# A change to a kernel

A Trainium2 kernel in raw Bass. Each change is traced through the code before it is run; then its result is given, and at the end why.

## The inputs

From the reference program:

~~~python
D_MODEL = 4096
BATCH = 1
SEQ = 256
DEPTH = 1
D_MIX = D_MODEL
MLSTM_WIDTH = D_MIX // 2
MLSTM_HEADS = 4
MLSTM_V_DIM = MLSTM_WIDTH // MLSTM_HEADS
MLSTM_QK_DIM = MLSTM_V_DIM // 2
MLSTM_QK_WIDTH = MLSTM_HEADS * MLSTM_QK_DIM
MLSTM_CHUNK = 64
CONV_WIDTH = 4
NSA_WIDTH = D_MIX - MLSTM_WIDTH
NSA_HEAD_DIM = 128
NSA_HEADS = NSA_WIDTH // NSA_HEAD_DIM
NSA_KV_GROUPS = 4
NSA_HPG = NSA_HEADS // NSA_KV_GROUPS
NSA_KV_WIDTH = NSA_KV_GROUPS * NSA_HEAD_DIM
CMP_BLOCK = 32
CMP_STRIDE = 16
SLC_BLOCK = 64
SLC_TOP_N = 16
WINDOW = 512
QUERY_BLOCK = 64
FORCE_BONUS = 1000.0
REL_BUCKETS = 32
REL_MAX_EXACT = REL_BUCKETS // 2
REL_MAX_DISTANCE = 1024
RMS_EPS = 1e-6
NEG_LOGIT = -1e30
SPLIT_SIZES = (
    MLSTM_QK_WIDTH, MLSTM_QK_WIDTH, MLSTM_WIDTH, MLSTM_WIDTH, MLSTM_WIDTH,
    MLSTM_HEADS, MLSTM_HEADS,
    NSA_WIDTH,
    NSA_KV_WIDTH, NSA_KV_WIDTH,
    NSA_KV_WIDTH, NSA_KV_WIDTH,
    NSA_KV_WIDTH, NSA_KV_WIDTH,
    3 * NSA_HEADS,
    NSA_WIDTH,
)
def setup_inputs(seed: int = 0) -> dict:
    key = jax.random.key(seed)
    ks = jax.random.split(key, 16)
    nrm = jax.random.normal
    f32 = jnp.float32
    return {
        "x": nrm(ks[0], (BATCH, SEQ, D_MODEL), f32),
        "norm_gain": 1.0 + 0.02 * nrm(ks[1], (D_MODEL,), f32),
        "w_in": nrm(ks[2], (D_MODEL, IN_COLS), f32) * D_MODEL ** -0.5,
        "w_conv": nrm(ks[3], (CONV_WIDTH, 2 * MLSTM_QK_WIDTH), f32) * CONV_WIDTH ** -0.5,
        "b_igate": 0.1 * nrm(ks[4], (MLSTM_HEADS,), f32),
        "b_fgate": 3.0 + 0.5 * nrm(ks[5], (MLSTM_HEADS,), f32),
        "mlstm_norm_gain": 1.0 + 0.02 * nrm(ks[6], (MLSTM_WIDTH,), f32),
        "cmp_k_pos": 0.1 * nrm(ks[7], (CMP_BLOCK, NSA_HEAD_DIM), f32),
        "cmp_k_w1": nrm(ks[8], (CMP_BLOCK, NSA_HEAD_DIM, NSA_HEAD_DIM), f32) * (CMP_BLOCK * NSA_HEAD_DIM) ** -0.5,
        "cmp_k_w2": nrm(ks[9], (NSA_HEAD_DIM, NSA_HEAD_DIM), f32) * NSA_HEAD_DIM ** -0.5,
        "cmp_v_pos": 0.1 * nrm(ks[10], (CMP_BLOCK, NSA_HEAD_DIM), f32),
        "cmp_v_w1": nrm(ks[11], (CMP_BLOCK, NSA_HEAD_DIM, NSA_HEAD_DIM), f32) * (CMP_BLOCK * NSA_HEAD_DIM) ** -0.5,
        "cmp_v_w2": nrm(ks[12], (NSA_HEAD_DIM, NSA_HEAD_DIM), f32) * NSA_HEAD_DIM ** -0.5,
        "rel_bias": 0.5 * nrm(ks[13], (REL_BUCKETS, NSA_HEADS), f32),
        "w_out": nrm(ks[14], (D_MIX, D_MODEL), f32) * D_MIX ** -0.5,
        "final_norm_gain": 1.0 + 0.02 * nrm(ks[15], (D_MODEL,), f32),
    }
def setup_inputs(seed=0):
    import zlib
    import numpy as np
    out = dict(_drawn_inputs(seed))
    spreads = {}
    factors = {'norm_gain': 3.787,
     'b_igate': 8.0,
     'mlstm_norm_gain': 7.184,
     'cmp_k_pos': 8.0,
     'cmp_k_w1': 2.716,
     'cmp_k_w2': 2.771,
     'cmp_v_pos': 5.289,
     'final_norm_gain': 2.826}
    for name, (base, spread) in spreads.items():
        noise = np.random.default_rng([zlib.crc32(name.encode()), seed]).standard_normal(out[name].shape)
        drawn = base * np.exp(spread * noise) if base else spread * noise
        out[name] = jnp.asarray(drawn.astype(out[name].dtype))
    for name, factor in factors.items():
        out[name] = (out[name] * factor).astype(out[name].dtype)
    return out
~~~

## The kernel

This version passes the check below. Parts that the changes do not touch are left out, as marked.

~~~python
import math
from contextlib import ExitStack
from dataclasses import dataclass
from typing import Any
import numpy as np
import concourse.bass as bass
from concourse import mybir
F32 = mybir.dt.float32
F32R = mybir.dt.float32r
ALU = mybir.AluOpType
ACT = mybir.ActivationFunctionType
AX = mybir.AxisListType.X
P = 128
T = 256
TT = T // P
D = 4096
KT_IN = D // P
BW = 512
PAIRS = KT_IN // 2
# ... lines 20 to 37 left out
B_KV, B_Q0, B_NSA, B_MLSTM, B_OUT = 0, 6, 7, 15, 30
N_OUT = D // BW
SMALL_PAIRS, CMP_PAIRS = 4, 4
EXTRA = SMALL_PAIRS + 2 * CMP_PAIRS
SMALL_K = KT_IN // SMALL_PAIRS
CMP_PL = CMP_S // CMP_PAIRS
MIXED = 2
def mixed_block():
    steps, extras = [], list(range(EXTRA))
    for c in range(PAIRS):
        if c % 2 == 1 or c >= 2 * SMALL_PAIRS:
            steps.append((extras.pop(0), None))
        steps.append((None, c))
    assert not extras
    return [(MIXED * PAIRS + j, *step) for j, step in enumerate(steps)]
# ... lines 53 to 61 left out
MIX_EARLY, MIX_LATE = PAIRS - 2, 11
MIX_TAIL, MIX_TURN = (10, 14, 18, 22, 26, 28, 31, 31), 1
MIX_M = PAIRS // 2
# ... lines 65 to 74 stand in the diff
    return tuple((c, h) for c in order for h in range(2))
def gates_in_turn(order):
    last = order[-2:]
    return interleaved(order[:-2]) + tuple((c, h) for h in range(2) for c in last)
# ... lines 79 to 86 left out
class Two:
    start: Any
    index: Any
    base: Any
    quads: int
    steps: tuple
    own: tuple
    shared: list
    s: tuple
    t: tuple
    def few(self, r):
        return self.steps[r][0] < self.quads
    def before(self, r):
        return self.base + self.within(r)
    def within(self, r):
        return sum(self.few(i) for i in range(0, r)) // 2
    def after(self):
        return self.base + self.quads
    def touches(self, r, h, t):
        c, block = self.steps[r]
        if self.few(r):
            return block == 0 and (h, t) != (1, 1)
        return block == h
    def opens(self, r, h, t):
        return not any(self.touches(i, h, t) for i in range(r))
    def closes(self, r, h, t):
        return not any(self.touches(i, h, t) for i in range(r + 1, len(self.steps)))
    def last(self, h):
        return max(r for r in range(len(self.steps)) if self.touches(r, h, 0))
# ... lines 116 to 133 left out
    return next(j for j, (_, _, last) in enumerate(BATCHES) if u <= last)
# ... lines 135 to 147 left out
def hybrid_layer(nc, x, x_cols_first, w_all, final_norm_gain,
                 consts, early_consts, toe_bias, s_lo_kept, out):
    ctx = ExitStack()
    with ctx:
        def sb(name, cols, dt=F32, parts=P):
            return ctx.enter_context(nc.sbuf_tensor(name, [parts, cols], dt))
        def sem(name):
            return ctx.enter_context(nc.semaphore(name))
        def by_head(name, n=HEADS_M):
            return sb(name, TT * n)[:, :].rearrange("p (a n) -> p a n", a=TT)
        def align(n, offset=0):
# ... lines 159 to 173 left out
        gained_x = nc.alloc_sbuf_tensor_at("gained_x", [P, KT_IN + KT_IN * T], F32,
                                           offset=gain_start)[:, :]
# ... lines 176 to 184 left out
        KIB = 1024
        arena_start = (nc.sbuf_base + 31) // 32 * 32
        sb("arena", (33 + 58) * KIB // 4 + KIB // 16)
        def at(name, kib, cols, dt=F32, parts=P):
            return nc.alloc_sbuf_tensor_at(name, [parts, cols], dt,
                                           offset=arena_start + int(kib * KIB))
        wide = at("wide", 0, TT * D)
        x_nat = wide[:, :].rearrange("p (a d) -> p a d", a=TT)
        mix_t = wide[:, 0:D].rearrange("p (k t) -> p k t", t=T)
        mix_m = wide[:, D:2 * D].rearrange("p (a c) -> p a c", a=TT)
        res = x_nat
# ... lines 196 to 201 left out
        Z = 33
# ... lines 203 to 209 left out
        q_hi, q_lo = [at(n, Z + 32 + 4 * i, HPG * T, F32R)[:, :].rearrange(
            "p (h t) -> p h t", t=T) for i, n in enumerate(("q_hi", "q_lo"))]
# ... lines 212 to 214 left out
        pt_hi, pt_lo = [at(n, Z + 48.25 + 4 * i, 1024, F32R) for i, n in enumerate(("pt_hi", "pt_lo"))]
# ... lines 216 to 221 left out
        qk_hi, qk_lo = [at(n, Z + 34.25 + 4 * i, 4 * T, F32R)[:, :].rearrange(
            "p (c t) -> p c t", t=T) for i, n in enumerate(("qk_hi", "qk_lo"))]
        mv_hi, mv_lo = [at(n, Z + 42.25 + 4 * i, TT * BW, F32R)[:, :].rearrange(
            "p (a c) -> p a c", a=TT) for i, n in enumerate(("mv_hi", "mv_lo"))]
        neg_m = at("neg_m", Z + 18, HEADS_M * T)[:, :].rearrange("p (h t) -> p h t", t=T)
        neg_m_diag = at("neg_m_diag", Z + 22, HEADS_M * T)[:, :].rearrange(
            "p (h t) -> p h t", t=T)
# ... lines 229 to 249 stand in the diff
                     [at("kv_10", Z + 40, BW), at("kv_11", Z + 24, BW)]]
        m_s_lo = forms("m_s_lo", Z + 30.25, F32R)
        m_t_hi, m_t_lo = [at(n, Z + 42.25 + 8 * i, 4 * BW, F32R)
                          for i, n in enumerate(("m_t_hi", "m_t_lo"))]
# ... lines 254 to 262 stand in the diff
        hid_n = at("hid_n", Z + 43, 2 * 2 * P, parts=ROWS)
        small_c = at("small_c", Z + 46, T, parts=2 * N_SMALL)
        hid = at("hid", Z + 40, 2 * 64)
# ... lines 266 to 299 left out
        acc = [[bank("acc_a0"), bank("acc_a1")], [bank("acc_b0"), bank("acc_b1")]]
        bxy = ctx.enter_context(nc.psum_tensor("bank_xy", [P, 1024], F32))
        bx, by = bxy[:, 0:512], bxy[:, 512:1024]
        bz, bv = bank("bank_z"), bank("bank_v")
# ... lines 304 to 306 left out
        def kv_two():
            return Two(KV0, 0, 0, len(SEVEN), interleaved(ORDER), ([by, bz], acc[1]),
                       [acc[0][0], acc[0][1], bx, bv], (kv_s_hi, kv_s_lo),
                       (kv_t_hi, kv_t_lo, kv_t_raw))
        per_head = len(SEVEN) + FEW_V
        def gates_two(h):
            return Two(4 * h * PAIRS + M0, 2 * h + 1, per_head * h + len(SEVEN), len(SEVEN),
                       gates_in_turn(ORDER_M), (acc[0], acc[1]), [bx, by, bz, bv],
                       (kv_s_hi, m_s_lo), (m_t_hi, m_t_lo, m_t_raw))
        def keys_two(h):
            return Two(4 * h * PAIRS + (M0 + TWO_STEPS), 2 * h + 2, per_head * h + 2 * len(SEVEN),
# ... lines 318 to 329 stand in the diff
            return t[:, 0:512].rearrange("p (b s) -> p b s", b=2)
        def compressed_keys():
            return by[:, 0:GROUPS * NP16].rearrange("p (g n) -> p g n", n=NP16).unsqueeze(1
                ).broadcast_to([P, 2, GROUPS, NP16])
        def logit_tiles(t):
            if t:
                return bxy[:, :].rearrange("p (j c) -> p j c", j=2)[:, :, NP16:NP16 + T]
            return bx[:, 0:2 * (NP16 + P)].rearrange("p (j c) -> p j c", j=2)[:, :, NP16:]
        def transposed_tiles(u):
            _, t = UNIT_ORDER[u]
            if t:
                return bz[:, :].rearrange("p (q c) -> p q c", c=P)
            return halves(bz)[:, :, 0:P]
# ... lines 343 to 421 left out
        kv_s_raw_done = sem("kv_s_raw_done")
# ... lines 423 to 426 left out
        s_lo_in = sem("s_lo_in")
        keys_scaled = sem("keys_scaled")
# ... lines 429 to 435 stand in the diff
        t13_hi = sem("t13_hi")
        t13_lo = sem("t13_lo")
# ... lines 438 to 441 left out
        two_sums_done = sem("two_sums_done")
        seven_free = sem("seven_free")
        eight_free = sem("eight_free")
# ... lines 445 to 455 left out
        TWO0 = (B_OUT + 1) * PAIRS + EXTRA
# ... lines 457 to 473 left out
        def _(sp):
# ... lines 475 to 527 left out
            for t in range(TT):
                for i in range(4):
# ... lines 530 to 536 left out
                    sp.dma_start(y_dram[:, t, cols], res[:, t, cols]).then_inc(stored, 16)
            sp.wait_ge(stored, 2 * 4 * 16)
        @block.tensor
        def _(pe):
# ... lines 541 to 730 left out
            def wait_for(free):
                for sem_, value in free:
                    pe.wait_ge(sem_, value)
            def eight(w, r, own_free=None, full=False):
# ... lines 735 to 737 left out
                for t in range(TT):
                    if own_free is not None and w.opens(r, h, t):
                        wait_for([own_free[h][t]])
                    for k in range(2):
# ... lines 742 to 744 left out
                        last = passes(w.own[h][t][:, :],
# ... lines 746 to 751 left out
            def seven(w, r, shared_free=(), sums_free=(), own_free=None):
                s, c, n = r % RING, w.steps[r][0], w.before(r)
                own, shared = w.own, w.shared
                first, final = w.within(r) == 0, w.within(r) + 1 == w.quads
                (sum_hi, sum_lo), (weights_hi, weights_lo, _) = w.s, w.t
# ... lines 757 to 763 stand in the diff
                def w_sum(i):
                    return [m[:, i * BW:(i + 1) * BW] for m in (weights_hi, weights_lo)]
                def into_own(h, t, a, b):
                    if own_free is not None and w.opens(r, h, t):
                        wait_for([own_free[h][t]])
                    return passes(own[h][t][:, :], a, b, w.opens(r, h, t), w.closes(r, h, t))
# ... lines 770 to 772 left out
                passes(shared[P1][:, :], x_tile(0, 0), w_tile(0, 0), first, final)
# ... lines 774 to 777 left out
                passes(shared[P5][:, :], x_sum(S1), w_sum(0), first, final)
                passes(shared[P7][:, :], x_sum(S3), w_sum(1), first, final)
                pe.wait_ge(lo_done, w.start + (r + 2))
                into_own(1, 0, x_sum(S4), w_tile(1, 1)).then_inc(pe_used, 1)
                pe.wait_ge(t24_lo, n + 1)
                into_own(0, 1, x_tile(1, 1), w_sum(2))
                passes(shared[P6][:, :], x_sum(S2), w_sum(3), first, final).then_inc(t_used, 1)
            def two(w, shared_free=(), sums_free=(), own_free=None, full=False, pieces={}):
                for r, (c, h) in enumerate(w.steps):
                    for piece in pieces.get(r, ()):
                        piece()
                    if not w.few(r):
                        eight(w, r, own_free, full)
                    elif h == 0:
                        seven(w, r, shared_free, sums_free, own_free)
# ... lines 793 to 907 left out
            def gates(h):
                two(gates_two(h), (), ((hm_done, h + 1), (s_lo_in, h * 16 + 16)),
                    own_blocks(4 * h + B_MLSTM), True, head_pieces(h))
            def keys(h):
                w = keys_two(h)
                two(w, ((seven_free, w.index),), (), own_blocks(4 * h + (B_MLSTM + 2)), True,
                    {CONV_KEYS: [lambda: conv_columns(h + 1, ((seven_free, w.index + 1),
                                                              (keys_scaled, h + 1)))]})
            def mix_columns(c):
                if c == MIX_M:
                    pe.wait_ge(seven_free, out_two(0).index)
# ... lines 919 to 922 left out
                for k in range(2):
                    for t in range(TT):
# ... lines 925 to 930 stand in the diff
                gates(h)
                keys(h)
            gates(HEADS_M - 1)
            for c in range(PAIRS):
                if MIX_TURN <= c < MIX_TURN + MIX_EARLY - MIX_M:
                    mix_columns(MIX_M + c - MIX_TURN)
                if MIX_LATE <= c < MIX_LATE + PAIRS - MIX_EARLY:
# ... lines 938 to 953 stand in the diff
                for c in range(PAIRS - RING, PAIRS):
                    if t == 0:
                        pe.wait_ge(lo_done, (N_OUT - 1 + B_OUT) * PAIRS + (c + extra + 1))
# ... lines 957 to 963 left out
        def _(act):
# ... lines 965 to 970 left out
            def split_small(s):
                cols = slice(s * 2 * BW, s * 2 * BW + SMALL_K * N_SMALL)
                act.activation(small_parts(w_hi, s)[:, :, 0, :], w_raw[:, cols].rearrange(
                    "p (k n) -> p k n", n=N_SMALL), ACT.Copy).then_inc(hi_done, 1)
            def split(q, s, turn):
# ... lines 976 to 982 left out
                act.activation(w_hi[:, cols], w_raw[:, cols], ACT.Copy).then_inc(hi_done, 1)
            def slot(b, c):
                n = c + LOOKAHEAD + extra
                split(b * PAIRS + n, n % RING,
                      b * (PAIRS // RING * LOADED) + LOADED * (n // RING + 1))
# ... lines 988 to 1001 left out
            def transposed(event, dst):
                act.wait_ge(tr_done, event + 1)
                act.activation(dst(0), tiles(bv[:, :]), ACT.Copy)
                act.activation(dst(1), tiles(bx[:, :]), ACT.Copy).then_inc(tr_hi, 1)
            def staged_values(b, dst):
                act.wait_ge(acc1_free, b + 1)
                act.wait_ge(acc0_free, b + 1)
                act.activation(dst, stage[:, :, :], ACT.Copy).then_inc(v_split_hi, 1)
# ... lines 1010 to 1020 left out
            def mix_hi(c):
                w = gates_two(HEADS_M - 1)
                act.wait_ge(pe_used, w.start + w.steps.index((c, 1)) + 1)
                if c < MIX_M:
                    act.wait_ge(az_free, GROUPS + 1)
                    act.activation(lhs_hi[:, 2 * c:2 * c + 2, :], mix_t[:, 2 * c:2 * c + 2, :],
                                   ACT.Copy).then_inc(ht_hi, 1)
# ... lines 1028 to 1035 left out
            act.activation(w_hi[:, 0:BW], w_raw[:, 0:BW], ACT.Copy).then_inc(half_hi, 1)
            act.wait_ge(w_loaded[0], LOADED)
            act.activation(w_hi[:, BW:2 * BW], w_raw[:, BW:2 * BW], ACT.Copy).then_inc(hi_done, 1)
            first_hi(1)
            act.wait_ge(second_half_in, 16)
            act.activation(w_hi[:, 2 * BW:3 * BW], w_raw[:, 2 * BW:3 * BW], ACT.Copy).then_inc(second_half_hi, 1)
            act.wait_ge(w_loaded[1], LOADED)
            act.activation(w_hi[:, 3 * BW:4 * BW], w_raw[:, 3 * BW:4 * BW], ACT.Copy).then_inc(hi_done, 1)
# ... lines 1044 to 1055 left out
            act.activation(spare[:, 2:3], gain_t[:, 0:1], ACT.Copy).then_inc(pre_act, 1)
# ... lines 1057 to 1077 left out
            def compressed_hi():
# ... lines 1079 to 1081 left out
                act.activation(vc[0:N_CMP, :], bz[0:N_CMP, :], ACT.Copy).then_inc(pre_act, 1)
# ... lines 1083 to 1094 left out
            def split_seven(w, r, sums_free=None):
                q, n = w.start + r, w.before(r)
                s = r % RING
                sum_hi, _, sum_raw = w.t
                act.wait_ge(pe_used, q - RING + 1)
                act.wait_ge(w_loaded[s], loads(w, r))
                cols = slice(2 * s * BW, (2 * s + 2) * BW)
                act.activation(w_hi[:, cols], w_raw[:, cols], ACT.Copy).then_inc(hi_done, 1)
                act.wait_ge(t13_raw, n + 1)
                if sums_free is not None and w.within(r) == 0:
                    act.wait_ge(*sums_free)
                if not isinstance(n, int) or n:
                    act.wait_ge(t_used, n)
                act.activation(sum_hi[:, 0:2 * BW], sum_raw[:, 0:2 * BW], ACT.Copy).then_inc(t13_hi, 1)
                act.wait_ge(pe_used, q - RING + 2)
                act.wait_ge(w_loaded[s + 1], loads(w, r))
                cols = slice((2 * s + 3) * BW, (2 * s + 4) * BW)
                act.activation(w_hi[:, cols], w_raw[:, cols], ACT.Copy).then_inc(hi_done, 1)
                act.wait_ge(lo_done, q + 1)
                act.activation(sum_hi[:, 2 * BW:].rearrange("p (i c) -> p i c", i=2),
                               sum_raw[:, :].rearrange("p (i c) -> p i c", i=3)[:, 0:3:2, :],
                               ACT.Copy).then_inc(t24_hi, 1)
            def copy_x1(w, dst):
                act.wait_ge(t_used, w.after())
                act.activation(dst, w.shared[P1][:, :], ACT.Copy).then_inc(x1_copied, 1)
# ... lines 1120 to 1128 left out
            def kv_sums_hi(f):
                act.wait_ge(kv_s_raw_done, SUM_ORDER.index(f) + 1)
                act.activation(kv_s_hi[:, f], kv_s_raw[:, f], ACT.Copy).then_inc(kv_s_hi_done, 1)
# ... lines 1132 to 1160 left out
            def group_pieces(g, last):
# ... lines 1162 to 1181 left out
                def outputs(j):
# ... lines 1183 to 1185 left out
                    act.activation(mix_t[:, bass.ds(g * HPG + heads[0], n), t * P:(t + 1) * P],
                                   bv[:, 0:n * P].rearrange("p (h t) -> p h t", t=P),
                                   ACT.Copy).then_inc(o_done, 1)
# ... lines 1189 to 1229 left out
            def head_pieces(h):
                b = 4 * h + B_MLSTM
                def conv_inputs():
                    act.wait_ge(tr_done, h + (T_MQK + 1))
                    last_tap(1)
                    act.activation(conv_in[:, 0:2, 3:PADT], tiles(bv[:, :]),
                                   ACT.Copy).then_inc(tr_hi, 1)
# ... lines 1237 to 1254 left out
                def qk_hi_part():
                    act.wait_ge(qk_done, h + 1)
                    act.activation(qk_hi[:, :, :], qk[:, :, :], ACT.Copy).then_inc(qk_hi_done, 1)
                def sw_hi_part():
                    act.wait_ge(sw_done, h + 1)
                    act.activation(sw_hi[:, :], sw[:, :], ACT.Copy).then_inc(sw_hi_done, 1)
# ... lines 1261 to 1307 left out
            def gates(h, late={}, behind=None):
                found = head_pieces(h)[0]
                for c, more in late.items():
                    found.setdefault(c, []).extend(more)
# ... lines 1312 to 1318 left out
            act.activation(m_shared[1][0], acc[1][0][:, :], ACT.Copy).then_inc(acc0_free, 1)
            with act.Fori(0, HEADS_M - 1) as h:
                gates(h, behind=keys_two(h))
# ... lines 1322 to 1328 stand in the diff
            def fetch_residual(n, i):
                act.dma_start(xres[:, i], x_cols[:, :, bass.ds(n * BW, BW)]).then_inc(xr_in[i], 16)
            def square(t, n):
                return act.activation(squared[:, :], res[:, t, n * BW:(n + 1) * BW], ACT.Square,
# ... lines 1333 to 1337 left out
                square(1, n).then_inc(sq_done, 1)
            for c in range(PAIRS):
                if MIX_TURN <= c < MIX_TURN + MIX_EARLY - MIX_M:
# ... lines 1341 to 1351 stand in the diff
            def residuals(p):
                for i in range(2):
                    fetch_residual(2 * p + 1 + i, i)
            def two_pieces(r):
                p, r = divmod(r, TWO_STEPS)
# ... lines 1357 to 1360 left out
                elif r == 6:
                    act.wait_ge(eight_free, p)
                    squares(2 * p - 1)
                    if p < TWOS:
                        act.wait_ge(seven_free, out_two(p).index)
                        residuals(p)
                    else:
# ... lines 1368 to 1374 stand in the diff
                                      .broadcast_to([P, D])).then_inc(gf_in, 16)
            for r in range(LOOKAHEAD, TWOS * TWO_STEPS + PAIRS):
                w, i = two_step(r)
                two_pieces(r)
                if r >= TWOS * TWO_STEPS or not w.few(i):
                    q = TWO0 + r
                    split(q, q % RING, LOADED * (q // RING + 1))
                elif w.steps[i][1] == 0:
                    split_seven(w, i)
# ... lines 1384 to 1388 left out
            for i in (1, 3):
                cols = slice(i * Y_COLS, min((i + 1) * Y_COLS, LAST))
                act.activation(res[:, 0, cols], res[:, 0, cols], ACT.Copy,
# ... lines 1392 to 1396 left out
        def _(dve):
# ... lines 1398 to 1403 left out
            def lo_small(s):
                cols = slice(s * 2 * BW, s * 2 * BW + SMALL_K * N_SMALL)
                dve.tensor_tensor(small_parts(w_hi, s)[:, :, 1, :], w_raw[:, cols].rearrange(
                    "p (k n) -> p k n", n=N_SMALL), small_parts(w_hi, s)[:, :, 0, :].bitcast(F32),
                    ALU.subtract).then_inc(lo_done, 1)
            def lo(q, s):
# ... lines 1410 to 1414 left out
                dve.tensor_tensor(w_lo[:, cols], w_raw[:, cols], w_hi[:, cols].bitcast(F32),
                                  ALU.subtract).then_inc(lo_done, 1)
            def slot(b, c):
                n = c + LOOKAHEAD + extra
                lo(b * PAIRS + n, n % RING)
# ... lines 1420 to 1439 left out
            def two(m, lead):
                return (lambda i: lead(m[0])[:, 2 * i:2 * i + 2, 0:T],
                        lambda i: lead(m[1])[:, 2 * i:2 * i + 2, 0:T])
# ... lines 1443 to 1486 left out
            dve.tensor_tensor(w_lo[:, 0:BW], w_raw[:, 0:BW], w_hi[:, 0:BW].bitcast(F32),
                              ALU.subtract).then_inc(half_lo, 1)
            dve.wait_ge(hi_done, 1)
            dve.tensor_tensor(w_lo[:, BW:2 * BW], w_raw[:, BW:2 * BW],
                              w_hi[:, BW:2 * BW].bitcast(F32), ALU.subtract).then_inc(lo_done, 1)
# ... lines 1492 to 1501 left out
            dve.tensor_reduce(ss[:, :], ss8[:, :, :], AX, ALU.add).then_inc(pre_dve, 1)
# ... lines 1503 to 1515 left out
            def hidden_columns():
                dve.wait_ge(pe_used, (MIXED + 1) * PAIRS + EXTRA)
                dve.tensor_copy(small_c[:, :], by[0:2 * N_SMALL, 0:T]).then_inc(small_up, 1)
# ... lines 1519 to 1566 left out
            def decay_columns():
                dve.wait_ge(pre_pe, 3)
                link(dve.tensor_copy(f_cum[:, :, :], bx[:, 0:8].rearrange("p (a h) -> p a h", a=TT)))
                dve.tensor_tensor(a_col[:, :, :], small[:, :, 0:HEADS_M], f_cum[:, :, :],
                                  ALU.subtract).then_inc(pre_dve, 1)
                dve.wait_ge(pre_act, 6)
                dve.tensor_tensor(k_lo[:, :, :, 0:NP16], compressed_keys(),
                                  k_hi[:, :, :, 0:NP16].bitcast(F32), ALU.subtract)
                link(dve.tensor_tensor(vc[2 * STACK:STACKED, :], bz[0:N_CMP, :],
                                       vc[0:N_CMP, :].bitcast(F32), ALU.subtract))
            def running_maximum():
                dve.wait_ge(pre_pe, 4)
                link(dve.tensor_copy(a_row[:, :], bx[0:4, 128:128 + T]))
                dve.tensor_tensor_scan(m_row[:, :], a_row[:, :], a_row[:, :], 0.0, ALU.max,
                                       ALU.max).then_inc(pre_dve, 1)
            def stabiliser():
                dve.wait_ge(pre_pe, 5)
                m = bx[:, 8:16].rearrange("p (a h) -> p a h", a=TT)
# ... lines 1585 to 1599 stand in the diff
                pair = slice(2 * c, 2 * c + 2)
                dve.tensor_tensor(kv_x[:, pair, :], lhs_hi[:, pair, :].bitcast(F32),
# ... lines 1602 to 1608 stand in the diff
                                         ALU.subtract)
                if f == SUM_ORDER[-1]:
                    last.then_inc(kv_s_lo_done, 1)
            for j, (q, _, _) in enumerate(mixed_block()):
                q += LOOKAHEAD
                lo(q, q % RING)
                if j == 4:
                    transposed(T_CV, *two(cin[1], by_group))
                elif j in range(6, 18, 2):
                    kv_input((j - 6) // 2)
                elif j in range(18, 26, 2):
                    kv_sum(SUM_ORDER[(j - 18) // 2])
# ... lines 1621 to 1623 left out
            stream(3, {3: [lambda: transposed(T_SK, *two((k_hi, k_lo), lambda m: m[:, 0, :, NP16:]))],
                       0: [hidden_columns], 2: [small_columns], 5: [hidden], 7: [sigmoids],
                       8: [lambda: kv_sum_lo(SUM_ORDER[0])], 10: [lambda: kv_sum_lo(SUM_ORDER[1])],
                       11: [lambda: kv_sum_lo(SUM_ORDER[2])], 13: [lambda: kv_sum_lo(SUM_ORDER[3])],
# ... lines 1628 to 1630 left out
            def lo_seven(w, r):
                q, n = w.start + r, w.before(r)
                s = r % RING
                sum_hi, sum_lo, sum_raw = w.t
                def tile(h, k, i=1):
                    return w_raw[:, (2 * (s + h) + k) * BW:(2 * (s + h) + k + i) * BW]
                def weights_lo(h, k, n_tiles):
                    cols = slice((2 * (s + h) + k) * BW, (2 * (s + h) + k + n_tiles) * BW)
                    return dve.tensor_tensor(w_lo[:, cols], w_raw[:, cols], w_hi[:, cols].bitcast(F32),
                                             ALU.subtract)
                sums = sum_raw[:, :].rearrange("p (i c) -> p i c", i=3)
                for h in range(2):
                    dve.wait_ge(w_loaded[s + h], loads(w, r))
                if not isinstance(n, int) or n:
                    dve.wait_ge(t24_lo, n)
                dve.tensor_tensor(sums[:, 0:2, :], tile(1, 0, 2).rearrange("p (i c) -> p i c", i=2),
                                  w_raw[:, 2 * s * BW:(2 * s + 4) * BW].rearrange(
                                      "p (i c) -> p i c", i=2)[:, :, 0:BW], ALU.subtract
                                  ).then_inc(t13_raw, 1)
                dve.wait_ge(t13_raw, n + 1)
                dve.tensor_tensor(sums[:, 2, :], sums[:, 1, :], tile(0, 0), ALU.add
                                  ).then_inc(t2_raw, 1)
                dve.wait_ge(hi_done, q + 1)
                weights_lo(0, 0, 2).then_inc(a_lo_done, 1)
                dve.wait_ge(t13_hi, n + 1)
                dve.tensor_tensor(sum_lo[:, 0:2 * BW], sum_raw[:, 0:2 * BW],
                                  sum_hi[:, 0:2 * BW].bitcast(F32), ALU.subtract).then_inc(t13_lo, 1)
                dve.wait_ge(t13_lo, n + 1)
                dve.wait_ge(t2_raw, n + 1)
                dve.tensor_tensor(sums[:, 0, :], tile(0, 1), sums[:, 2, :], ALU.subtract
                                  ).then_inc(lo_done, 1)
                dve.wait_ge(hi_done, q + 2)
                weights_lo(1, 1, 1).then_inc(lo_done, 1)
                dve.wait_ge(t24_hi, n + 1)
                dve.tensor_tensor(sum_lo[:, 2 * BW:].rearrange("p (i c) -> p i c", i=2), sums[:, 0:3:2, :],
                                  sum_hi[:, 2 * BW:].bitcast(F32).rearrange("p (i c) -> p i c", i=2),
                                  ALU.subtract).then_inc(t24_lo, 1)
            def shared_products(w, into, part):
                (p1, u), (w_, v) = (into[0][0], into[1][0]), (into[0][1], into[1][1])
                x = w.shared
                if part == 0:
                    dve.wait_ge(x1_copied, w.index + 1)
                else:
                    dve.wait_ge(two_sums_done, w.index * 3 + part)
                dst, a, b, done = ((u, x[P6], p1, two_sums_done), (w_, x[P7], u, two_sums_done),
                                   (v, x[P5], w_, two_sums_done), (u, x[P5], u, seven_free))[part]
                dve.tensor_tensor(dst, a[:, :], b, ALU.add).then_inc(done, 1)
            def own_products(w, into, h):
                dve.wait_ge(seven_free, w.index + 1)
# ... lines 1680 to 1795 left out
            def head_pieces(h):
# ... lines 1797 to 1816 left out
                def qk_lo_part():
                    dve.wait_ge(qk_hi_done, h + 1)
                    dve.tensor_tensor(qk_lo[:, :, :], qk[:, :, :], qk_hi[:, :, :].bitcast(F32),
                                      ALU.subtract).then_inc(qk_lo_done, 1)
# ... lines 1821 to 1825 left out
                def scores_lo():
                    dve.wait_ge(sw_hi_done, h + 1)
                    dve.tensor_tensor(sw_lo[:, :], sw[:, :], sw_hi[:, :].bitcast(F32),
                                      ALU.subtract).then_inc(sw_lo_done, 1)
# ... lines 1830 to 1853 left out
                def own_sums(w, i):
                    for t, ins in enumerate(own_products(w, m_shared, i)):
                        ins.then_inc((acc0_free, acc1_free)[t], 1)
# ... lines 1857 to 1881 left out
            def gates(h, late=(), behind=None):
                two_stream(gates_two(h), piece_map(*head_pieces(h)[0], *late), behind)
            def keys(h):
                _, _, gates_at, sums_at, own_sums = head_pieces(h)
# ... lines 1886 to 1889 left out
                own_sums(keys_two(h), 1)
            stream(B_MLSTM, piece_map(*head_pieces(0)[1](CONV_V)))
            dve.wait_ge(pe_used, B_MLSTM * PAIRS + (PAIRS + extra))
            dve.tensor_copy(m_shared[1][1], acc[1][1][:, :]).then_inc(acc1_free, 1)
# ... lines 1894 to 1896 left out
                keys(h)
            chain.leave(HEADS_M - 1)
            def input_sum(f):
# ... lines 1900 to 1916 stand in the diff
                    if t == 0:
                        dve.wait_ge(acc0_full, full)
                        dve.wait_ge(xr_in[0], turn)
                    else:
                        dve.wait_ge(pe_used, n * PAIRS + ((B_OUT + 1) * PAIRS + EXTRA))
                    dve.tensor_tensor(res[:, t, cols], acc[0][t][:, :], xres[:, 0, t, :],
                                      ALU.add).then_inc((out0_free, out1_free)[t], 1)
            for c in range(PAIRS):
                if MIX_TURN <= c < MIX_TURN + MIX_EARLY - MIX_M:
# ... lines 1926 to 1932 stand in the diff
                return slice((2 * p + 1 + h) * BW, (2 * p + 2 + h) * BW)
            def shared_sums(p, part):
                two = out_two(p)
                x = two.shared
                u, w = two_sums[:, 0:BW], two_sums[:, BW:]
                if part == 0:
# ... lines 1939 to 1946 stand in the diff
                    dve.tensor_tensor(res[:, 0, out_cols(p, 1)], u, xres[:, 1, 0, :], ALU.add)
                elif part == 2:
                    dve.wait_ge(two_sums_done, 3 * two.index + 2)
                    for h in (1, 0):
                        last = dve.tensor_tensor(res[:, 1, out_cols(p, h)], w, xres[:, h, 1, :], ALU.add)
                    last.then_inc(two_sums_done, 1)
                else:
                    dve.wait_ge(two_sums_done, 3 * two.index + 3)
                    for t in range(TT):
                        cols = out_cols(p, 1)
                        last = dve.tensor_tensor(res[:, t, cols], x[P5][:, :], res[:, t, cols], ALU.add)
                    last.then_inc(seven_free, 1)
            def own_sums(p, h):
                two = out_two(p)
                dve.wait_ge(seven_free, two.index + 1)
                dve.wait_ge(pe_used, two.start + two.last(h) + 1)
                for t in range(TT):
                    cols = out_cols(p, h)
                    last = dve.tensor_tensor(res[:, t, cols], two.own[h][t][:, :], res[:, t, cols],
                                             ALU.add)
                if h == 1:
                    last.then_inc(eight_free, 1)
            def gain_piece(i):
# ... lines 1970 to 1973 left out
                last = dve.tensor_tensor(res[:, i % TT, cols], res[:, i % TT, cols], gain_f[:, cols],
                                         ALU.mult)
                if i == 7:
                    last.then_inc(gained, 1)
            def two_pieces(r):
# ... lines 1979 to 1990 stand in the diff
                w, i = two_step(r)
                two_pieces(r)
                if r >= TWOS * TWO_STEPS or not w.few(i):
                    q = TWO0 + r
                    lo(q, q % RING)
                elif w.steps[i][1] == 0:
                    lo_seven(w, i)
            def final_sum(t):
                dve.wait_ge(sq_last, t + 1)
                dve.tensor_reduce(ss[:, t:t + 1], ssf[:, t, :], AX, ALU.add).then_inc(ssf_sum, 1)
            def last_columns(t):
                return dve.scalar_tensor_tensor(res[:, t, LAST:], res[:, t, LAST:], fr[:, t:t + 1],
                                                gain_f[:, LAST:], ALU.mult, ALU.mult)
            add_residual(N_OUT - 1, B_OUT + 2, 16 * (TWOS + 2), [0])
# ... lines 2005 to 2100 left out
def weight_stream(w_in, w_out, cmp_k_w1, cmp_v_w1):
# ... lines 2102 to 2106 left out
    def extra(i):
        found = np.zeros((P, 2 * BW), w_in.dtype)
        if i < SMALL_PAIRS:
            rows = w_in[i * SMALL_K * P:(i + 1) * SMALL_K * P]
# ... lines 2111 to 2121 left out
    for c in ORDER:
# ... lines 2123 to 2136 left out
            blocks = keys(h + 1)
            pairs += [blocks[i][c] for c, i in keys_first(FEW_V)]
    outs = [block(w_out, run(n * BW), [(c + PAIRS // 2) % PAIRS for c in range(PAIRS)])
# ... lines 2140 to 2146 stand in the diff
def kernel(x, norm_gain, w_in, w_conv, b_igate, b_fgate, mlstm_norm_gain,
           cmp_k_pos, cmp_k_w1, cmp_k_w2, cmp_v_pos, cmp_v_w1, cmp_v_w2,
           rel_bias, w_out, final_norm_gain):
# ... lines 2150 to 2166 left out
    for name, a in arrays.items():
        a = np.ascontiguousarray(a)
        feed[f"in_{name}"] = a
        args.append(nc.dram_tensor(f"in_{name}", a.shape, mybir.dt.from_np(a.dtype),
# ... lines 2171 to 2176 left out
~~~

## The check

Each version is built for the chip and then run in the instruction-level simulator with its race detector on. The run must end, and the outputs must be finite and agree with the reference within bounds. A version can fail by a data race, a semaphore race, a deadlock, NaN or inf, wrong values, a read of memory that it has not written, or a refusal by the build. The simulator fills memory that was never written with NaN and refuses most reads of bytes that still belong to an earlier tile.

## Change 1, to the kernel above

~~~diff
--- before.py
+++ after.py
@@ -65,10 +65,12 @@
 TWOS = 3
 SEVEN = tuple(range(6))
 ORDER = (6, 7, 0, 8, 1, 9, 2, 10, 3, 11, 4, 12, 5, 13, 14, 15)
+ORDER_O = (7, 0, 8, 1, 9, 2, 10, 3, 11, 4, 12, 5, 13, 6, 14, 15)
+FEW_O = 7
 ORDER_M = (6, 7, 8, 0, 9, 1, 10, 2, 11, 3, 12, 4, 13, 5, 14, 15)
 FEW_V = 4
 S1, S2, S3, S4 = range(4)
-SUM_ORDER, SUMS = (S1, S3, S2, S4), 5
+SUM_ORDER, SUMS, SUMS_LO = (S1, S3, S2, S4), (5, 6, 7, 10), (9, 9, 11, 13)
 P1, P5, P6, P7 = range(4)
 TWO_STEPS = 2 * PAIRS
 def interleaved(order):
@@ -229,21 +231,24 @@
         wexp = at("wexp", Z + 50.25, 384)
         sw = at("sw", Z + 51.75, 384)
         sw_hi, sw_lo = [at(n, Z + 53.25 + 1.5 * i, 384, F32R) for i, n in enumerate(("sw_hi", "sw_lo"))]
-        def forms(name, kib, dt):
-            return at(name, kib, 4 * len(SEVEN) * P, dt)[:, :].rearrange(
+        def forms(name, kib, dt, n=len(SEVEN)):
+            return at(name, kib, 4 * n * P, dt)[:, :].rearrange(
                 "p (f c t) -> p f c t", f=4, t=P)
         t_hi, t_lo = [at(n, Z + 8 * i, 4 * BW, F32R) for i, n in enumerate(("t_hi", "t_lo"))]
-        s_hi, s_lo = [forms(n, Z + 16 + 12 * i, F32R) for i, n in enumerate(("s_hi", "s_lo"))]
-        t_raw = at("t_raw", Z + 40, 3 * BW)
-        x1_copy = at("x1_copy", Z + 40, BW)
+        s_hi, s_lo = [forms(n, Z + 16 + 14 * i, F32R, FEW_O) for i, n in enumerate(("s_hi", "s_lo"))]
+        t_raw = at("t_raw", Z + 44, 3 * BW)
+        x1_copy = at("x1_copy", Z + 44, BW)
         kv_x = at("kv_x", Z + 30, 2 * len(SEVEN) * T)[:, :].rearrange("p (k t) -> p k t", t=T)
         kv_s_raw = forms("kv_s_raw", Z + 18, F32)
         in_s_start = (nc.sbuf_base + 31) // 32 * 32
         kv_s_hi = sb("in_s_hi", 4 * len(SEVEN) * P, F32R)[:, :].rearrange(
             "p (f c t) -> p f c t", f=4, t=P)
         kv_s_lo = forms("kv_s_lo", Z + 4, F32R)
-        s_raw = nc.alloc_sbuf_tensor_at("s_raw", [P, 4 * len(SEVEN) * P], F32, offset=in_s_start)[
-            :, :].rearrange("p (f c t) -> p f c t", f=4, t=P)
+        s_raw_tiles = nc.alloc_sbuf_tensor_at("s_raw", [P, 3 * FEW_O * P], F32, offset=in_s_start)[
+            :, :].rearrange("p (f c t) -> p f c t", f=3, t=P)
+        s_raw = {S1: s_raw_tiles[:, 0], S2: s_raw_tiles[:, 1], S3: s_raw_tiles[:, 2],
+                 S4: s_raw_tiles[:, 2]}
+        squared = nc.alloc_sbuf_tensor_at("squared", [P, BW], F32, offset=in_s_start)
         kv_t_hi, kv_t_lo = at("kv_t_hi", Z + 48.25, 4 * BW, F32R), at("kv_t_lo", Z + 32, 4 * BW, F32R)
         kv_t_raw = at("kv_t_raw", Z + 24, 3 * BW)
         kv_shared = [[at("kv_00", Z + 30, BW), at("kv_01", Z + 42, BW)],
@@ -254,9 +259,8 @@
         m_t_raw = at("m_t_raw", Z + 4, 3 * BW)
         m_gate = at("m_gate", Z + 10, TT * BW)[:, :].rearrange("p (a c) -> p a c", a=TT)
         m_shared = [[m[:, t, :] for t in range(TT)] for m in (stage, m_gate)]
-        two_sums = at("two_sums", Z + 42, 2 * BW)
-        xres = at("xres", Z + 46, 2 * TT * BW)[:, :].rearrange("p (n a c) -> p n a c", n=2, a=TT)
-        squared = at("squared", Z + 54, BW)
+        two_sums = at("two_sums", Z + 46, 2 * BW)
+        xres = at("xres", Z + 50, 2 * TT * BW)[:, :].rearrange("p (n a c) -> p n a c", n=2, a=TT)
         gain_f = at("gain_f", Z, D)
         junk = at("junk", Z + 36, 1024)
         warm = at("warm", Z + 46, BW, F32R)
@@ -318,12 +322,12 @@
                        FEW_V, keys_first(FEW_V), (acc[0], acc[1]), [bx, by, bz, bv],
                        (kv_s_hi, m_s_lo), (m_t_hi, m_t_lo, m_t_raw))
         def out_two(p):
-            a, b = [acc[0][0], acc[0][1], bx, bv], [acc[1][0], acc[1][1], by, bz]
-            own, shared = (b, a) if p % 2 == 0 else (a, b)
+            a, b = (*acc[0], bv, bx), (*acc[1], bz, by)
+            own, x = (b, a) if p % 2 == 0 else (a, b)
             n = gates_two(HEADS_M - 1)
-            return Two(TWO0 + p * TWO_STEPS, n.index + 1 + p, n.after() + p * len(SEVEN), len(SEVEN),
-                       interleaved(ORDER), (own[0:2], own[2:4]), shared, (s_hi, s_lo),
-                       (t_hi, t_lo, t_raw))
+            return Two(TWO0 + p * TWO_STEPS, n.index + 1 + p, n.after() + p * FEW_O, FEW_O,
+                       interleaved(ORDER_O), (own[0:2], own[2:4]), [x[0], x[3], x[1], x[2]],
+                       (s_hi, s_lo), (t_hi, t_lo, t_raw))
         def conv_tap(h, c, j):
             return conv_w[:, bass.ds(h * 8 + ((c // 2) * 8 + c % 2) * 4 + j, 1)]
         def halves(t):
@@ -429,7 +433,7 @@
         tap_done = sem("tap_done")
         s_raw_done = sem("s_raw_done")
         s_hi_done = sem("s_hi_done")
-        s_lo_done = sem("s_lo_done")
+        s_sums_lo = sem("s_sums_lo")
         t13_raw = sem("t13_raw")
         t2_raw = sem("t2_raw")
         a_lo_done = sem("a_lo_done")
@@ -757,7 +761,7 @@
                 def x_tile(t, k):
                     return [m[:, 2 * c + k, t * P:(t + 1) * P] for m in (lhs_hi, lhs_lo)]
                 def x_sum(f):
-                    return [m[:, f, SEVEN.index(c), :] for m in (sum_hi, sum_lo)]
+                    return [m[:, f, c, :] for m in (sum_hi, sum_lo)]
                 def w_tile(h, k):
                     cols = slice((2 * (s + h) + k) * BW, (2 * (s + h) + k + 1) * BW)
                     return w_hi[:, cols], w_lo[:, cols]
@@ -925,6 +929,10 @@
                         last = pe.transpose((by, bz)[c % 2][:, k * T + t * P:k * T + (t + 1) * P],
                                             mix_m[:, t, col + k * P:col + (k + 1) * P], ident)
                 last.then_inc(ht_ready, 1)
+            def shared_banks(p):
+                sums = 3 * out_two(p).index
+                return [((two_sums_done, sums + 1), (two_sums_done, sums + 1)),
+                        ((two_sums_done, sums + 2), (seven_free, out_two(p).index + 1))]
             spread_m()
             stream(B_MLSTM, 1, {CONV_V: [lambda: conv_columns(0, ((seven_free, 1),))]})
             with pe.Fori(0, HEADS_M - 1) as h:
@@ -938,16 +946,15 @@
                     mix_columns(MIX_EARLY + c - MIX_LATE)
                 pe.wait_ge(ht_lo, PAIRS + c + 1)
                 pair(B_OUT, c, 0, ((acc0_free, B_OUT - 1), (acc1_free, B_OUT - 1)))
-            pe.wait_ge(s_lo_done, 1)
+            pe.wait_ge(s_sums_lo, len(SUM_ORDER))
             for p in range(TWOS):
                 if p == 0:
                     pe.wait_ge(acc0_free, B_OUT)
                     pe.wait_ge(acc1_free, B_OUT)
                     two(out_two(p), ((out0_free, 1), (out1_free, 1)))
                 else:
-                    pe.wait_ge(seven_free, out_two(p).index)
-                    two(out_two(p), ((eight_free, p),))
-            pe.wait_ge(seven_free, out_two(TWOS).index)
+                    two(out_two(p), ((eight_free, p),), (), shared_banks(p - 1))
+            wait_for(shared_banks(TWOS - 1)[0])
             for c in range(PAIRS - RING):
                 pair(N_OUT - 1 + B_OUT, c, 0)
             for t in range(TT):
@@ -1322,7 +1329,7 @@
                 keys(h)
             def input_sums_hi(f):
                 act.wait_ge(s_raw_done, SUM_ORDER.index(f) + 1)
-                act.activation(s_hi[:, f], s_raw[:, f], ACT.Copy).then_inc(s_hi_done, 1)
+                act.activation(s_hi[:, f], s_raw[f], ACT.Copy).then_inc(s_hi_done, 1)
             gates(HEADS_M - 1, piece_map(*[(MIX_TAIL[c], lambda c=c: mix_hi(c)) for c in range(MIX_M)]))
             last_gates = piece_map(*head_pieces(HEADS_M - 1)[2](*GATES_LAST))
             x_cols = x[0].rearrange("(a p) d -> p a d", p=P)
@@ -1341,11 +1348,14 @@
                     mix_hi(MIX_M + c - MIX_TURN)
                 if MIX_LATE <= c < MIX_LATE + PAIRS - MIX_EARLY:
                     mix_hi(MIX_EARLY + c - MIX_LATE)
-                slot(B_OUT, c)
+                if c < PAIRS - 1:
+                    slot(B_OUT, c)
+                else:
+                    split_seven(out_two(0), 2)
                 for piece in last_gates.get(c, ()):
                     piece()
-                if SUMS < c <= SUMS + len(SUM_ORDER):
-                    input_sums_hi(SUM_ORDER[c - SUMS - 1])
+                if c - 1 in SUMS:
+                    input_sums_hi(SUM_ORDER[SUMS.index(c - 1)])
                 if c == RESIDUAL:
                     act.wait_ge(ym_done, HEADS_M)
                     fetch_residual(0, 0)
@@ -1368,7 +1378,7 @@
                         fetch_residual(N_OUT - 1, 0)
                 elif r == 8 and p:
                     squares(2 * p)
-                elif r == 29 and p < TWOS:
+                elif r == 31 and p < TWOS:
                     copy_x1(out_two(p), x1_copy[:, :])
                     if p == TWOS - 1:
                         act.dma_start(gain_f[:, :], final_norm_gain.rearrange("(o n) -> o n", o=1)
@@ -1585,15 +1595,15 @@
                 dve.tensor_scalar(m_neg.rearrange("p h a -> p a h"), m, -1.0, None, ALU.mult)
                 dve.tensor_tensor(e_neg_m[:, :, :], f_cum[:, :, :], m, ALU.add
                                   ).then_inc(pre_dve, 1)
-            def tile_sum(f, rows, raw, done):
-                tiles_of = rows[:, 0:2 * len(SEVEN), :].rearrange("p (c k) (t q) -> p c k t q", k=2, t=2)
+            def tile_sum(f, rows, raw, done, n=len(SEVEN)):
+                tiles_of = rows[:, 0:2 * n, :].rearrange("p (c k) (t q) -> p c k t q", k=2, t=2)
                 a11, a12, a21, a22 = [tiles_of[:, :, k, t, :] for t in range(TT) for k in range(2)]
                 a, b, op = {S1: (a21, a22, ALU.add), S3: (a11, a21, ALU.subtract),
-                            S2: (raw[:, S1], a11, ALU.subtract),
-                            S4: (a12, raw[:, S2], ALU.subtract)}[f]
+                            S2: (raw[S1], a11, ALU.subtract),
+                            S4: (a12, raw[S2], ALU.subtract)}[f]
                 if f in (S2, S4):
                     dve.wait_ge(done, SUM_ORDER.index({S2: S1, S4: S2}[f]) + 1)
-                dve.tensor_tensor(raw[:, f], a, b, op).then_inc(done, 1)
+                dve.tensor_tensor(raw[f], a, b, op).then_inc(done, 1)
             def kv_input(c):
                 if c == 0:
                     dve.wait_ge(ht_lo, PAIRS)
@@ -1602,7 +1612,7 @@
                                   lhs_lo[:, pair, :].bitcast(F32), ALU.add).then_inc(kv_x_done, 1)
             def kv_sum(f):
                 dve.wait_ge(kv_x_done, len(SEVEN))
-                tile_sum(f, kv_x, kv_s_raw, kv_s_raw_done)
+                tile_sum(f, kv_x, [kv_s_raw[:, i] for i in range(4)], kv_s_raw_done)
             def kv_sum_lo(f):
                 dve.wait_ge(kv_s_hi_done, SUM_ORDER.index(f) + 1)
                 last = dve.tensor_tensor(kv_s_lo[:, f], kv_s_raw[:, f], kv_s_hi[:, f].bitcast(F32),
@@ -1900,17 +1910,18 @@
                 if f == S1:
                     dve.wait_ge(num_ready, HEADS_M)
                     dve.wait_ge(az_free, GROUPS + 1)
-                tile_sum(f, mix_t, s_raw, s_raw_done)
+                if f == S4:
+                    dve.wait_ge(s_sums_lo, SUM_ORDER.index(S3) + 1)
+                tile_sum(f, mix_t, s_raw, s_raw_done, FEW_O)
             def input_sum_lo(f):
                 dve.wait_ge(s_hi_done, SUM_ORDER.index(f) + 1)
-                last = dve.tensor_tensor(s_lo[:, f], s_raw[:, f], s_hi[:, f].bitcast(F32), ALU.subtract)
-                if f == SUM_ORDER[-1]:
-                    last.then_inc(s_lo_done, 1)
+                dve.tensor_tensor(s_lo[:, f], s_raw[f], s_hi[:, f].bitcast(F32), ALU.subtract
+                                  ).then_inc(s_sums_lo, 1)
             gates(HEADS_M - 1, [(MIX_TAIL[c], lambda c=c: mix_lo(c)) for c in range(MIX_M)])
             late = piece_map(*head_pieces(HEADS_M - 1)[2](*PRODUCTS_LAST))
             for i, f in enumerate(SUM_ORDER):
-                late.setdefault(SUMS + i, []).append(lambda f=f: input_sum(f))
-                late.setdefault(SUMS + 5 + i, []).append(lambda f=f: input_sum_lo(f))
+                late.setdefault(SUMS_LO[i], []).append(lambda f=f: input_sum_lo(f))
+                late.setdefault(SUMS[i], []).append(lambda f=f: input_sum(f))
             def add_residual(n, full, turn, tiles=range(TT)):
                 cols = slice(n * BW, (n + 1) * BW)
                 for t in tiles:
@@ -1926,7 +1937,10 @@
                     mix_lo(MIX_M + c - MIX_TURN)
                 if MIX_LATE <= c < MIX_LATE + PAIRS - MIX_EARLY:
                     mix_lo(MIX_EARLY + c - MIX_LATE)
-                slot(B_OUT, c)
+                if c < PAIRS - 1:
+                    slot(B_OUT, c)
+                else:
+                    lo_seven(out_two(0), 2)
                 for piece in late.get(c, ()):
                     piece()
             def out_cols(p, h):
@@ -1939,8 +1953,8 @@
                     dve.wait_ge(x1_copied, two.index + 1)
                     dve.wait_ge(xr_in[0], 16 * (p + 2))
                     dve.wait_ge(xr_in[1], 16 * (p + 1))
+                    dve.tensor_tensor(res[:, 0, out_cols(p, 0)], x[P1][:, :], xres[:, 0, 0, :], ALU.add)
                     dve.tensor_tensor(u, x[P6][:, :], x1_copy[:, :], ALU.add).then_inc(two_sums_done, 1)
-                    dve.tensor_tensor(res[:, 0, out_cols(p, 0)], x[P1][:, :], xres[:, 0, 0, :], ALU.add)
                 elif part == 1:
                     dve.wait_ge(two_sums_done, 3 * two.index + 1)
                     dve.tensor_tensor(w, x[P7][:, :], u, ALU.add).then_inc(two_sums_done, 1)
@@ -1979,12 +1993,15 @@
                 p, r = divmod(r, TWO_STEPS)
                 if p == 0 and r == LOOKAHEAD:
                     add_residual(0, B_OUT + 1, 16)
-                elif r in (2, 3) and p:
-                    own_sums(p - 1, r - 2)
-                elif p < TWOS and r >= 30:
-                    shared_sums(p, r - 30)
-                elif p and r < 2:
-                    shared_sums(p - 1, r + 2)
+                elif r in (1, 2) and p:
+                    if r == 1:
+                        shared_sums(p - 1, 3)
+                    own_sums(p - 1, r - 1)
+                elif p and r == 0:
+                    shared_sums(p - 1, 1)
+                    shared_sums(p - 1, 2)
+                elif p < TWOS and r == 31:
+                    shared_sums(p, 0)
                 elif p == TWOS and GAINS <= r < GAINS + 8:
                     gain_piece(r - GAINS)
             for r in range(LOOKAHEAD, TWOS * TWO_STEPS + PAIRS):
@@ -2140,7 +2157,7 @@
             for n in range(N_OUT)]
     pairs += outs[0]
     for p in range(TWOS):
-        for c in ORDER:
+        for c in ORDER_O:
             pairs += [outs[2 * p + 1][c], outs[2 * p + 2][c]]
     pairs += outs[N_OUT - 1]
     return np.concatenate(pairs)
~~~

### Trace

1. Hunks in order.
- Constants: `ORDER_O`, `FEW_O = 7`, `SUMS` as a tuple, `SUMS_LO`.
- Arena: `s_lo`, `t_raw`, `x1_copy`, `two_sums`, `xres` move and `s_hi` grows; `s_raw` becomes three tiles; `squared` moves onto the `s_raw` bytes.
- `out_two`: seven quads, new bank roles.
- `s_lo_done` becomes `s_sums_lo`; `x_sum` indexes by `c`.
- PE: `shared_banks`, used as `own_free` and before the last block.
- ACT and DVE: at `c == 15` of B_OUT a seven step replaces `slot`; the sum schedule changes.
- `copy_x1` moves to r 31; the DVE pieces move to r 31, 0, 1, 2.
- `tile_sum` takes a list or dict; the host stream uses `ORDER_O`.

2. Space. One form is 7*128*4 = 3.5 KiB, four make 14 KiB. `t_hi` Z+0..8, `t_lo` 8..16, `s_hi` 16..30, `s_lo` 30..44, `t_raw` 44..50, `x1_copy` 44..46, `two_sums` 46..50, `xres` 50..58. In bytes, the arena has 91*1024 + 256 = 93440; `xres` ends at (33+58)*1024 = 93184. It fits. `s_raw` is 3*7*128*4 = 10752 bytes inside the 12288 of `in_s_hi`; `squared` is 2048.

3. Order and weights. `ORDER_O` holds 0..15 once each. `few` is c < 7; those c stand at positions 1,3,...,13, so seven steps start at r = 2,6,...,26. For these r, `s = r % RING` is 2 for a ring of four, and s+1 = 3 stays inside. The host loop emits both output blocks in `ORDER_O`. `x_sum` reads index c in 0..6 of seven; for the older passes `SEVEN.index(c)` equalled c.

4. Counters. `out_two(p)` has base `n.after() + p * FEW_O`, one count per seven step. The steps r=2 and r=26 give n = base and base+6, and `after()` = base+7 is the next base. `within(2)` = 0, so `first` holds there; `within(26)+1` = 7 gives `final`.

5. Does any step at the B_OUT seam go missing or run twice? `slot(B_OUT, 15)` would serve n = 15 + LOOKAHEAD + extra. The value of LOOKAHEAD is left out; the replacement names r=2, which matches 3 beside a four-slot ring. `split_seven(out_two(0), 2)` covers r=2 and 3; the loop then starts at r=3, which is few with h=1, so neither branch runs. The counts agree if LOOKAHEAD is 3.

6. Can the early seven step hang? ACT waits `pe_used` for TWO0-1 and TWO0, which PE reaches after pair 15 of B_OUT. Its weights were split earlier and the mix columns 14, 15 are made at c = 11, 12. DVE waits `hi_done`, `t13_hi`, `t24_hi`, all from ACT's same step; ACT waits `t13_raw` and `lo_done` q+1, which DVE issues before it needs `hi_done` q+2. PE at r=2 then waits `out0_free`, given by `add_residual` at DVE r=3, whose inputs are block 0 products and `xr_in`. No cycle.

7. Input sums. DVE: S1 at 5, S3 at 6, S2 at 7, lows of S1 and S3 at 9, S4 at 10, low of S2 at 11, low of S4 at 13. ACT: 6, 7, 8, 11. Does S4 overwrite S3's raw tile too soon? The low of S3 waits `s_hi_done` 2, so ACT has read it; S4 waits `s_sums_lo` 2, so DVE has read it. S4 also waits `s_raw_done` 3 for S2. PE waits `s_sums_lo` 4. DVE c=9 needs ACT c=7 and ACT c=11 needs DVE c=10: forward only. Values: S1=a21+a22, S2=S1-a11, S3=a11-a21, S4=a12-S2, unchanged. The KV caller passes a list of four views, indexed alike.

8. `mix_t` rows 0..13 are read; it holds 16, in res[:,0,:]. The first `res` write is `add_residual` later on DVE, after the sums.

9. New overlaps with the last head. `s_lo` for S4 covers Z+40.5..44 and meets `mv_hi` and `m_t_hi`, among others; `xres` meets, among others, `wexp`, `sw`, `sw_hi`, `sw_lo`, `m_t_lo`. S1 waits `num_ready` HEADS_M, after PE's numerator, and the residual fetch waits `ym_done` HEADS_M. `t_hi` now lands at c=15 on `m_gate`; the last head's mix columns were transposed at c=11, 12, so its gating is over. The low of S3 now writes Z+37..40.5 at c=9, where `junk` lies at 36..40. Whether ACT uses `junk` then stands in left-out lines; no finding can rest on it.

10. `squared` over `s_raw`. Its writer is ACT; the last DVE reader is the low of S4 at c=13, before `add_residual`. Squares need finished `res`, signalled by later DVE increments. The wait for block 0 is left out, but later ones wait `eight_free`.

11. Banks. Even p: P1=acc00, P5=bx, P6=acc01, P7=bv; own = (acc10, acc11), (bz, by). Odd p: own = (acc00, acc01), (bv, bx). So p=1's own banks are P1, P6, P7, P5 of p=0. `shared_banks`: P1 and P6 at `two_sums_done` +1. Is P1 read by then? `copy_x1` precedes through `x1_copied`, and the `res` add from P1 now stands before the incrementing op on DVE's strict FIFO. P7 at +2: part 1 reads it. P5 at `seven_free` index+1: part 3 reads it. Each closes on its own line. From p=1 to p=2 the roles mirror: by and bz follow the same indices.

12. Shared banks of p=1 are own banks of p=0; the seven at r=2 waits `eight_free` p, incremented after both `own_sums`. The last block uses acc set 0, and p=2 has acc00, acc01 as P1, P6: `shared_banks(2)[0]` covers both.

13. Turn of a pass, DVE. r=31: part 0; next r=0: parts 1, 2; r=1: part 3, own h=0; r=2: own h=1, then `lo_seven`. Own h=0 needs PE through r=30, h=1 through r=31; weights for both are already split. PE at next r=1 needs `seven_free`, issued before that step's `lo`. ACT's `copy_x1` at r=31 needs the seven at r=26, supplied through r=27. No block.

14. `t_raw` against `x1_copy` and `two_sums`. `copy_x1` waits `t_used`, behind PE's `t24_lo`, so all raw sums are read. The next writer of `t_raw` is DVE at r=2, after parts 0..3 on that queue. u, w and `res` reads wait on `two_sums_done` 1, 2, 3.

15. `xres` refill at r=6 waits `seven_free` of the previous pass, past its reads in parts 0..2. `gain_f` over `t_hi`/`t_lo` follows `copy_x1`'s `t_used` wait, so PE has finished there.

16. Weighing. No printed line gives a fault. The riskiest new access is PE opening p=1's own block in P1's bank while the shared sums are still in progress; the reordered add before `then_inc(two_sums_done, 1)` closes it. Residual doubt lies in unseen last-head buffers under the earlier `s_lo`, `t_hi` and `xres` writes. The forecast is a pass.

Verdict before the run: it passes the check (chance of passing: 77 in 100).

### Result

The version passed the check. It also gave the right result on a Trainium2 chip.

## Why change 1 passed

A near version deadlocked:

~~~text
DeadlockException: Deadlock detected!
simulate(): machine quiescent with 45 timeline(s) still parked — deadlock:
  core 0 I-12650: parked on SemWait { wait: SyncWait { sync_type: semaphore, id: 130, ant_name: Some("hi_done"), wait_mode: sem_ge_imm, wait_value: Some(514), wait_reg: None }, receive_overhead_ns: 7 }
  core 0 I-13289: parked on SemWait { wait: SyncWait { sync_type: semaphore, id: 222, ant_name: Some("ssf_sum"), wait_mode: sem_ge_imm, wait_value: Some(1), wait_reg: None }, receive_overhead_ns: 35 }
[cut]
~~~

From that version to this one:

~~~diff
--- before.py
+++ after.py
@@ -1349,9 +1349,12 @@
                 if MIX_LATE <= c < MIX_LATE + PAIRS - MIX_EARLY:
                     mix_hi(MIX_EARLY + c - MIX_LATE)
-                slot(B_OUT, c)
+                if c < PAIRS - 1:
+                    slot(B_OUT, c)
+                else:
+                    split_seven(out_two(0), 2)
                 for piece in last_gates.get(c, ()):
                     piece()
-                if c in SUMS:
-                    input_sums_hi(SUM_ORDER[SUMS.index(c)])
+                if c - 1 in SUMS:
+                    input_sums_hi(SUM_ORDER[SUMS.index(c - 1)])
                 if c == RESIDUAL:
                     act.wait_ge(ym_done, HEADS_M)
@@ -1935,5 +1938,8 @@
                 if MIX_LATE <= c < MIX_LATE + PAIRS - MIX_EARLY:
                     mix_lo(MIX_EARLY + c - MIX_LATE)
-                slot(B_OUT, c)
+                if c < PAIRS - 1:
+                    slot(B_OUT, c)
+                else:
+                    lo_seven(out_two(0), 2)
                 for piece in late.get(c, ()):
                     piece()
~~~

The easiest place to break is the seam before the first seven-product step. `ORDER_O` puts quad 0 second, so `out_two(0)` has that step at r = 2, its second block at r = 3. One call must serve both: the loop from `LOOKAHEAD` (3 fits, unprinted) meets r = 3 as few with h = 1, and neither branch runs.

The near version still ran `slot(B_OUT, c)` at c = 15 on both engines. That treated r = 2 as a plain block; nothing split r = 3 or made the first sums. With `TWO0` = 31*16+12 = 508, `hi_done` stood at 511 after r = 2, and r = 4 and r = 5 took it to 513. The next `split_seven`, at r = 6, waits for PE's first `pe_used` in the step at r = 2, which needs the `a_lo_done` that the missing `lo_seven` would have raised. Plain r = 5 is q = 513, so its low part needs 514: the value in the message. I-12650 is likely that VectorE wait; the message names no engine. The `ssf_sum` wait is likely tail fallout.

`split_seven(out_two(0), 2)` and `lo_seven(out_two(0), 2)` supply two `hi_done`, two `lo_done`, the `a_lo_done` and the sums. The rule comes from the code: each stream position is prepared exactly once, in the form PE consumes. The changed `input_sums_hi` condition closes no cycle.

The trace in hindsight. Step 5 decided it: the replacement call covers r = 2 and 3, and the loop skips r = 3. It rests on the left-out `LOOKAHEAD`; the message's 514 agrees with 3. Step 6 adds that the early call cannot block.

Step 9 is false in "`t_hi` now lands at c=15 on `m_gate`": `t_hi` is Z+0..8, `m_gate` Z+10..14, so `t_lo` (Z+8..16) lies over it.

Steps 9 and 10 left doubts in unseen lines: last-head buffers, `junk`, the wait of block 0's squares. The simulator pass reports no fault there, and the chip's result was right, which does not prove every order. The bank analysis in steps 11 and 12 recounts correctly.

To carry over. When a reordering moves the first two-block step into the lookahead of the preceding loop, check at the seam that every stream position is prepared once, by the routine its consumer expects, and compare the semaphore totals on both sides.
